# A change to a kernel

A Trainium2 kernel in raw Bass. Each change is traced through the code before it is run; then its result is given, and at the end why.

## The inputs

From the reference program:

~~~python
D_MODEL = 1024
BATCH = 1
SEQ = 512
DEPTH = 1
DEC_BATCH = 8
DEC_SEQ = 1
PAST_LEN = 2048
PAGE_SIZE = 128
HEAD_DIM = 64
N_HEADS = 8
N_KV_HEADS = 2
GROUP = N_HEADS // N_KV_HEADS
ATTN_WIDTH = N_HEADS * HEAD_DIM
KV_WIDTH = N_KV_HEADS * HEAD_DIM
POOL_WIDTH = D_MODEL - ATTN_WIDTH
POOL_WINDOWS = (2, 4, 8, 16)
POOL_GROUP = POOL_WIDTH // len(POOL_WINDOWS)
POOL_BUF = max(POOL_WINDOWS) - 1
IN_WIDTH = ATTN_WIDTH + 2 * KV_WIDTH + POOL_WIDTH
WINDOW = 128
ATTN_BLOCK = 128
N_BUCKETS = 32
MAX_EXACT = 16
REL_MAX_DIST = 128
N_EXPERTS = 32
TOP_K = 4
D_FF = D_MODEL
SWIGLU_LIMIT = 7.0
SWIGLU_ALPHA = 1.702
MOE_BLOCK = 128
EPS = 1e-6
NEG_INF = -1e30
kernel_name = "hybrid_swa_pool_moe_adaln_step"
_drawn_inputs = setup_inputs
def setup_inputs(seed: int = 0) -> dict:
    key = jax.random.key(seed)
    ks = jax.random.split(key, 26)
    def nrm(k, shape, scale):
        return jax.random.normal(k, shape, jnp.float32) * scale
    W_BUF = min(WINDOW, PAST_LEN)
    D = D_MODEL
    return {
        'x_prompt': nrm(ks[0], (BATCH, SEQ, D), 1.0),
        'x_sample': nrm(ks[1], (DEC_BATCH, DEC_SEQ, D), 1.0),
        'cache_k': nrm(ks[2], (DEPTH, DEC_BATCH, W_BUF, N_KV_HEADS, HEAD_DIM), 1.0),
        'cache_v': nrm(ks[3], (DEPTH, DEC_BATCH, W_BUF, N_KV_HEADS, HEAD_DIM), 1.0),
        'state_pool': nrm(ks[4], (DEPTH, DEC_BATCH, POOL_BUF, POOL_WIDTH), 1.0),
        'c_prompt': nrm(ks[5], (BATCH, D), 1.0),
        'c_sample': nrm(ks[6], (DEC_BATCH, D), 1.0),
        'rel_bias': nrm(ks[7], (N_BUCKETS, N_HEADS), 0.5),
        'norm_mix': 1.0 + nrm(ks[8], (DEPTH, D), 0.1),
        'w_ada': nrm(ks[9], (DEPTH, D, 6 * D), D ** -0.5),
        'b_ada': nrm(ks[10], (DEPTH, 6 * D), 0.02),
        'w_in': nrm(ks[11], (DEPTH, D, IN_WIDTH), D ** -0.5),
        'q_norm': 1.0 + nrm(ks[12], (DEPTH, HEAD_DIM), 0.1),
        'k_norm': 1.0 + nrm(ks[13], (DEPTH, HEAD_DIM), 0.1),
        'sinks': nrm(ks[14], (DEPTH, N_HEADS), 1.0),
        'w_pool': nrm(ks[15], (DEPTH, len(POOL_WINDOWS), POOL_GROUP, POOL_GROUP), POOL_GROUP ** -0.5),
        'pool_scale': 0.5 + nrm(ks[16], (DEPTH, POOL_WIDTH), 0.1),
        'w_out': nrm(ks[17], (DEPTH, D, D), D ** -0.5),
        'norm_ffn': 1.0 + nrm(ks[18], (DEPTH, D), 0.1),
        'w_router': nrm(ks[19], (DEPTH, D, N_EXPERTS), D ** -0.5),
        'b_router': nrm(ks[20], (DEPTH, N_EXPERTS), 0.01),
        'w1': nrm(ks[21], (DEPTH, N_EXPERTS, D, 2 * D_FF), D ** -0.5),
        'b1': nrm(ks[22], (DEPTH, N_EXPERTS, 2 * D_FF), 0.01),
        'w2': nrm(ks[23], (DEPTH, N_EXPERTS, D_FF, D), D_FF ** -0.5),
        'b2': nrm(ks[24], (DEPTH, N_EXPERTS, D), 0.01),
    }
def setup_inputs(seed=0):
    import zlib
    import numpy as np
    out = dict(_drawn_inputs(seed))
    spreads = {}
    factors = {'b1': 8.0, 'b2': 8.0}
    for name, (base, spread) in spreads.items():
        noise = np.random.default_rng([zlib.crc32(name.encode()), seed]).standard_normal(out[name].shape)
        drawn = base * np.exp(spread * noise) if base else spread * noise
        out[name] = __import__('jax').numpy.asarray(drawn.astype(out[name].dtype))
    for name, factor in factors.items():
        out[name] = (out[name] * factor).astype(out[name].dtype)
    return out
~~~

## The kernel

This version passes the check below. Parts that the changes do not touch are left out, as marked.

~~~python
from contextlib import ExitStack
import numpy as np
import concourse.bass as bass
from concourse import mybir
from concourse.alu_op_type import AluOpType as ALU
ACT = mybir.ActivationFunctionType
AX_X = mybir.AxisListType.X
F32, F32R, BF16, I32, U32 = (mybir.dt.float32, mybir.dt.float32r, mybir.dt.bfloat16, mybir.dt.int32,
                             mybir.dt.uint32)
P = 128
D = 1024
SEQ, NS = 512, 8
TOK = SEQ + NS
HD, NH, NKV, GROUP = 64, 8, 2, 4
# ... lines 15 to 20 left out
TP = SEQ // P
TT = TP + 1
ROWS = [P] * TP + [NS]
TURN = [0, 1, 2, TP, 3]
KC = D // P
# ... lines 26 to 65 left out
for after, unit in zip(FREED, LOADS[RING:]):
# ... lines 67 to 74 left out
    total, at = [0] * RING, {}
    for unit in LOADS:
        total[SLOT[unit]] += 16 * unit_dmas(*unit)
        at[unit] = total[SLOT[unit]]
# ... lines 79 to 86 left out
def build(nc, i, o):
    m = Record()
    m.i, m.o = i, o
    with ExitStack() as ctx:
# ... lines 91 to 97 left out
        def at(name, shape, dt, offset):
            return nc.alloc_sbuf_tensor_at(name, shape, dt, offset=offset)
# ... lines 100 to 104 left out
        m.bank = [ctx.enter_context(nc.psum_tensor(f"bank{b}", [P, 512], F32)) for b in range(8)]
        m.ident = small("ident", [P, P])
# ... lines 107 to 119 left out
        m.m8 = small("m8", [P, NH])
        m.negm = small("negm", [P, NH])
        m.esink = small("esink", [P, NH])
        m.den = small("den", [P, NH])
        m.rden = small("rden", [P, NH])
        m.sinks_bc = small("sinks_bc", [P, NH])
# ... lines 126 to 132 left out
        m.qsT = small("qsT", [P, NKV, NS, GROUP])
        m.bias64 = small("bias64", [64, P + 1])
        m.rec = small("rec_sb", [P, 4, BUF + 1])
        m.dTs = small("dTs", [P, 4, NS])
# ... lines 137 to 142 left out
            return t
        raw0 = (kept_end + 63) // 64 * 64
        SLOT_B = 2048 * 4
        m.raw = at("raw", [P, RING, 2048], F32, raw0)
        wproj0 = raw0 + 7 * SLOT_B
        m.w_in = at("w_in_sb", [P, KC, IN_W], F32, wproj0)
        m.w_out = at("w_out_sb", [P, KC, D], F32, wproj0)
        m.Kc = at("Kc", [P, NS, P], F32, raw0 + 6 * SLOT_B)
        m.relrep = at("relrep", [NE + 1, NH, P], F32, raw0 + 6 * SLOT_B)
        m.Vc = at("Vc", [P, NS, P], F32, raw0 + 6 * SLOT_B + 4096)
        H0 = raw0 + UNITS * SLOT_B
        s3 = raw0 + 3 * SLOT_B
        m.w_pool = at("w_pool_sb", [P, 4, P], F32, s3)
        m.sp = at("sp", [NS * BUF, PW], F32, s3 + 2048)
        m.spT = at("spT", [P, 4, NS, BUF], F32, s3 + 4096)
        m.oh_line = at("oh_line_sb", [NE + 1, 3 * P], F32, s3 + 6144)
        m.vrow = at("vrow", [12, P], F32, s3 + 7680)
        m.line = at("line", [P, NH, LINE], F32, raw0 + 4 * SLOT_B)
        m.bada = at("bada", [9, D], F32, raw0 + 4 * SLOT_B + 12288)
        m.crow = at("crow", [9, D], F32, raw0 + 4 * SLOT_B + 12288)
        m.xs = at("xs", [P, TT, D], F32, H0)
        m.hT = at("hT", [P, KC, TOK], F32, H0 + 20480)
        m.mixT = at("mixT", [P, KC, TOK], F32, H0 + 20480)
        m.zero = at("zero", [P, D], F32, H0 + 37120)
        m.qT = at("qT", [P, 4, TOK], F32, H0 + 37120)
        m.kT = at("kT", [P, NKV, TOK], F32, H0 + 45440)
        m.vt = at("vt", [P, TT, KVW], F32, H0 + 49600)
        m.U = at("U", [P, 4, BUF + SEQ], F32, H0 + 52160)
        m.Us = at("Us", [P, 4, NS], F32, H0 + 60608)
        m.xn = at("xn", [P, 2, D], F32, H0 + 60736)
        m.bias = at("bias", [P, NH, 2 * P], F32, H0 + 60736)
        m.gm_s = at("gm_s", [NS, D], F32, H0 + 60736)
        m.g2_s = at("g2_s", [NS, D], F32, H0 + 64832)
        m.bb = at("bb", [NE, 3 * D], F32, H0 + 68928)
        m.bb_lo = at("bb_lo", [NE, 3 * D], F32R, H0 + 68928)
        m.Pb = at("Pb", [P, NH, 2 * P], F32, H0 + 68928)
        m.zs = at("zs", [NS, 768], F32, H0 + 68928)
        m.KcT = at("KcT", [P, NS, P], F32, H0 + 68928)
        m.h2 = at("h2", [P, 2, D], F32, H0 + 68928)
        m.PT = at("PT", [P, 2, 512], F32, H0 + 77120)
        m.sT = at("sT", [P, 64], F32, H0 + 77120)
        m.P64 = at("P64", [64, P], F32, H0 + 77376)
        m.PTs = at("PTs", [P, 64], F32, H0 + 77888)
        m.attn = at("attn", [P, NH * HD], F32, H0 + 81216)
        m.sq = at("sq", [P, 640], F32, H0 + 83264)
        m.qn = at("qn", [P, 512], F32, H0 + 85824)
        m.kd = at("kd", [P, NKV, 2, HD], F32, H0 + 87872)
        m.la = at("la", [P, BUF + SEQ], F32, H0 + 83264)
        m.lb = at("lb", [P, BUF + SEQ], F32, H0 + 85376)
        m.dT = at("dT", [P, SEQ], F32, H0 + 87488)
        m.s2_s = at("s2_s", [NS, D], F32, H0 + 83264)
        m.bb_hi = at("bb_hi", [NE, 3 * D], F32R, H0 + 89600)
        m.gm_bc = at("gm_bc", [P, D], F32, H0 + 89600)
        m.g2_bc = at("g2_bc", [P, D], F32, H0 + 93696)
        m.s2_bc = at("s2_bc", [P, D], F32, H0 + 97792)
        m.nf = at("nf", [9, D], F32, H0 + 97792)
        m.mrow = at("mrow", [9, 2, 512], F32, H0 + 101888)
        m.ulast = at("ulast", [BUF, PW], F32, H0 + 101888)
        m.uslast = at("uslast", [NS, PW], F32, H0 + 81216)
        m.w_router = at("w_router_sb", [P, KC, NE], F32, H0 + 87488)
        m.oh_s = at("oh_s_sb", [NE + 1, P + 1], F32, H0 + 105984)
        m.relb = at("relb", [NE + 1, NH], F32, H0 + 106528)
        m.rel64 = at("rel64", [NE + 1, NS, NH], F32, H0 + 106560)
        m.kn = at("kn", [P, 2, KVW], F32, H0 + 105984)
        m.h2T = at("h2T", [P, KC, P], F32, H0 + 37120)
        m.junk = at("junk", [P, D], F32, H0 + 41216)
        r0 = H0 + 55936
        r_at = [r0]
        def rt(name, shape, dt=F32):
            t = at(name, shape, dt, r_at[0])
            r_at[0] += (int(np.prod(shape[1:])) * size[dt] + 31) // 32 * 32
            return t
        m.ones_b = rt("ones_b", [P, P], BF16)
        m.tri = rt("tri", [P, P], BF16)
        m.iota_e = rt("iota_e", [P, NE])
# ... lines 218 to 287 left out
        m.skew = dram("skew", [NH, P * LINE], F32)
# ... lines 289 to 297 left out
def head(nc, m):
    i, o, bank, sem = m.i, m.o, m.bank, m.sem
# ... lines 300 to 345 left out
    s.skew_out = signal("skew_out")
# ... lines 347 to 354 left out
    s.vt_ready = signal("vt_ready")
# ... lines 356 to 360 left out
    s.qk_ready = signal("qk_ready")
# ... lines 362 to 373 left out
    s.dTs_ready = signal("dTs_ready")
    s.pm_ready = signal("pm_ready")
    s.pm_done = signal("pm_done")
    s.pms_ready = signal("pms_ready")
    s.pms_done = signal("pms_done")
# ... lines 379 to 390 left out
    s.at_ev = signal("at_ev")
    s.kc_tr = signal("kc_tr")
    s.kcT_ready = signal("kcT_ready")
    s.qs_ready = signal("qs_ready")
    s.s_sc = signal("s_sc")
    s.s_scT = signal("s_scT")
# ... lines 397 to 405 left out
    s.mr_ready = signal("mr_ready")
# ... lines 407 to 431 left out
    s.ur_ready = signal("ur_ready")
# ... lines 433 to 440 left out
    ADA = 24
    CHUNKS = ADA // 2
    WHOLE = 8
    ada_bank = [bank[2 + c % 2] if c < 4 else bank[2] for c in range(CHUNKS)]
    def tok(t):
        return slice(t * P, t * P + ROWS[t])
    def load_unit(sp, e, p, u):
        if (p, u) in EARLY:
            raw, landed = m.early[p, u][:], m.early_in
        else:
            raw, landed = m.raw[:, SLOT[p, u], :], m.raw_in[SLOT[p, u]]
        if u >= W1_UNITS:
            f = 2 * (u - W1_UNITS)
            src = w2[ds(e), f * P:(f + 2) * P, :].rearrange("e (k p) n -> p (e k) n", k=2)
            sp.dma_start(raw.rearrange("p (k n) -> p k n", k=2), src).then_inc(landed, 16)
        elif ORDER[p] == "A":
            j = u // 4
            for kk in range(2):
                k = 2 * (u % 4) + kk
                src = w1[ds(e), k * P:(k + 1) * P, :].rearrange("e p (h c) -> p (e h) c", h=2)
                sp.dma_start(raw[:, kk * D:(kk + 1) * D].rearrange("p (h c) -> p h c", h=2),
                             src[:, :, j * 512:(j + 1) * 512]).then_inc(landed, 16)
        else:
            src = w1[ds(e), u * P:(u + 1) * P, :].rearrange("e p n -> p (e n)")
            sp.dma_start(raw, src).then_inc(landed, 16)
    m.load_unit = load_unit
    with nc.Block() as block:
        @block.sync
        def _(sp):
# ... lines 470 to 484 left out
            def store_mod(c):
                k, half = (c - 4) // 2, c % 2
                sp.wait_ge(s.mr_ready, c + 1)
# ... lines 488 to 490 left out
            for n in range(ADA_SLOTS):
                load_ada(n)
                load_x(n)
            for t in range(ADA_SLOTS, TT):
                load_x(t)
            sp.wait_ge(s.c_tr, 1)
            load_bada(0)
            for n in range(ADA_SLOTS, ADA):
                load_ada(n)
                if n == 7:
                    sp.dma_start(m.w_in[:], i["w_in"][0].rearrange("(k p) n -> p k n", p=P)).then_inc(s.win_in, 16)
                if n % 4 == 2:
                    sp.wait_ge(s.mr_ready, n // 2 - 1)
                    load_bada(n // 4)
                if n in (12, 14, 16, 18):
                    if n == 12:
                        sp.wait_ge(s.z_ready, TT)
                        sp.wait_ge(s.u_ready, 4)
                    k = n - 12
                    sp.dma_start(m.w_out[:, k:k + 2, :],
                                 i["w_out"][0, k * P:(k + 2) * P, :].rearrange("(k p) n -> p k n", p=P)
                                 ).then_inc(s.wout_in, 16)
                if n >= 14 and n % 2 == 0:
                    store_mod(n // 2 - 3)
            sp.wait_ge(s.bb_out, 32)
            sp.wait_ge(s.mod_out, 32)
            def load_bc(k, dst):
                sp.dma_start(dst[:], m.modd[k, NS:NS + 1, :].to_broadcast([P, D])).then_inc(s.bc_in, 16)
            sp.wait_ge(s.ada_used, ADA)
            load_bc(0, m.gm_bc)
            store_mod(9)
            store_mod(10)
            sp.wait_ge(s.mod_out, 16 * 7)
            load_bc(2, m.g2_bc)
            load_bc(1, m.s2_bc)
# ... lines 526 to 539 stand in the diff
            sp.wait_ge(s.ur_ready, 1)
            sp.dma_start(out_u, m.ulast[:]).then_inc(s.ulast_out, 16)
            def store_rows(t):
                n = TURN.index(t)
                sp.wait_ge(s.h2_ready, n + 1)
                sp.dma_start(m.h2d[tok(t), :], m.h2[0:ROWS[t], n % 2, :]).then_inc(h2_free[n % 2], 16)
                sp.dma_start(y_rows(o, t), m.xs[0:ROWS[t], t, :]).then_inc(m.x1_out, 16)
            for t in TURN[:3]:
                store_rows(t)
            sp.wait_ge(s.xo_ready, TT)
            for u in range(7, 9):
                load_unit(sp, 0, 0, u)
            sp.wait_ge(s.h2_tr, 2 * TT)
            for u in range(9, UNITS - 1):
                load_unit(sp, 0, 0, u)
            sp.wait_ge(m.x1_out, 3 * 16)
            load_unit(sp, 1, 1, 0)
            load_unit(sp, 1, *EARLY[0])
            sp.wait_ge(s.ulast_out, 16)
            sp.wait_ge(h2_free[0], 3 * 16)
            sp.wait_ge(h2_free[1], 2 * 16)
        @block.gpsimd
        def _(gp):
            gp.memset(m.ident[:], 0.0).then_inc(s.pad_ready, 1)
            gp.wait_ge(s.pad_ready, 1)
            gp.affine_select(out=m.ident[:], in_=m.ident[:], compare_op=ALU.not_equal, fill=1.0, base=0,
                             pattern=[[-1, P]], channel_multiplier=1).then_inc(s.ident_ready, 1)
            gp.wait_ge(s.ident_ready, 1)
            gp.memset(m.relb[NE:NE + 1, :], 1.0).then_inc(s.pad_ready, 1)
            for dst, src in ((m.relb[0:NE, :], i["rel_bias"]),
                             (m.rel64[0:NE], i["rel_bias"].unsqueeze(1).to_broadcast([NE, NS, NH])),
                             (m.rel64[NE:NE + 1], i["sinks"].unsqueeze(1).to_broadcast([1, NS, NH])),
                             (m.oh_line[:], i["oh_line"]), (m.oh_s[:], i["oh_s"]),
                             (m.sinks_bc[:], i["sinks"].to_broadcast([P, NH])),
                             (m.qn_bc[:], i["q_norm"].to_broadcast([P, HD])),
# ... lines 575 to 578 left out
                             (m.w_pool[:], i["w_pool"][0].rearrange("g k n -> k g n")),
# ... lines 580 to 599 left out
            gp.wait_ge(s.line_ready, NH)
            gp.dma_start(m.skew.rearrange("h (p n) -> p h n", n=LINE), m.line[:]).then_inc(s.skew_out, 16)
            gp.dma_start(m.Kc[:], ck.rearrange("b j g d -> j b (g d)")).then_inc(s.kv_in, 16)
            gp.dma_start(m.Vc[:], cv.rearrange("b j g d -> j b (g d)")).then_inc(s.kv_in, 16)
            gp.wait_ge(s.skew_out, 16)
            gp.wait_ge(s.x_tr, 2 * TT)
            for h in range(NH):
# ... lines 607 to 615 left out
            gp.wait_ge(s.qk_ready, TT)
            gp.wait_ge(s.vt_ready, TT)
            gp.dma_start(m.Kc[0:1, :, :], m.kn[0:NS, 1, :]).then_inc(s.newkv_in, 16)
# ... lines 619 to 709 left out
        def _(act):
# ... lines 711 to 756 left out
            for t in range(TT):
# ... lines 758 to 766 left out
                nc.scalar.copy(m.vt[0:R, t, :], zk[0:R, KVW:2 * KVW]).then_inc(s.vt_ready, 1)
                act.wait_ge(s.hss_ready, t + 1)
                if t:
                    act.wait_ge(s.qk_ready, t)
# ... lines 771 to 780 left out
            def exps(t):
# ... lines 782 to 785 left out
                for h in range(NH):
# ... lines 787 to 802 left out
            def take_attn(t):
                act.wait_ge(s.at_tr, t + 1)
                nc.scalar.copy(m.mixT[:, 0:4, tok(t)],
                               bank[3][:].rearrange("p (k n) -> p k n", k=4)).then_inc(s.at_ev, 1)
# ... lines 807 to 816 left out
            act.wait_ge(s.pms_ready, 1)
            for g in range(4):
                nc.scalar.activation(m.mixT[:, 4 + g, SEQ:TOK], bank[2][:, g * NS:(g + 1) * NS], ACT.Copy,
                                     scale=m.vecsT[:, 8 + g:9 + g]).then_inc(s.pms_done, 1)
# ... lines 821 to 883 left out
        def _(v):
# ... lines 885 to 894 left out
            def mod_row(c):
# ... lines 896 to 913 left out
                added.then_inc(s.mr_ready, 1)
# ... lines 915 to 929 left out
            v.tensor_copy(m.relrep[:], m.relb[:].unsqueeze(2).to_broadcast([NE + 1, NH, P])).then_inc(s.rel_ready, 1)
            mod_row(2)
            for h in range(NH):
# ... lines 933 to 963 left out
            for t in range(TT):
# ... lines 965 to 977 left out
                v.tensor_tensor(m.qn[0:R, :].rearrange("p (h d) -> p h d", d=HD),
                                zq[0:R, :].rearrange("p (h d) -> p h d", d=HD),
                                m.hrs[0:R, 0:NH].unsqueeze(2).to_broadcast([R, NH, HD]), ALU.mult).then_inc(s.qn_raw, 1)
                keys = m.kn[0:R, t // TP, :].rearrange("p (g d) -> p g d", d=HD)
                v.tensor_tensor(keys, zk[0:R, 0:KVW].rearrange("p (g d) -> p g d", d=HD),
                                m.hrs[0:R, NH:].unsqueeze(2).to_broadcast([R, NKV, HD]), ALU.mult).then_inc(s.kn_raw, 1)
                v.wait_ge(s.qn_raw, t + 1)
                v.tensor_tensor(m.qn[0:R, :].rearrange("p (h d) -> p h d", d=HD),
                                m.qn[0:R, :].rearrange("p (h d) -> p h d", d=HD),
                                m.qn_bc[0:R, :].unsqueeze(1).to_broadcast([R, NH, HD]), ALU.mult)
                v.wait_ge(s.kn_raw, 2 * t + 1)
                v.tensor_tensor(keys, keys, m.kn_bc[0:R, :].unsqueeze(1).to_broadcast([R, NKV, HD]),
# ... lines 990 to 992 left out
                v.tensor_copy(m.kd[0:R, :, 1, :], keys).then_inc(s.qk_ready, 1)
# ... lines 994 to 1002 left out
            for g, w in enumerate(WINDOWS):
                v.tensor_reduce(m.dTs[:, g, :], m.spT[:, g, :, BUF + 1 - w:], AX_X, ALU.add).then_inc(s.spool_step, 1)
            v.wait_ge(s.spool_step, 4)
            v.wait_ge(s.Us_ready, 1)
            v.tensor_tensor(m.dTs[:], m.dTs[:], m.Us[:], ALU.add).then_inc(s.spool_step, 1)
            v.wait_ge(s.spool_step, 5)
            for g, w in enumerate(WINDOWS):
                v.scalar_tensor_tensor(m.dTs[:, g, :], m.dTs[:, g, :], 1.0 / w, m.Us[:, g, :], ALU.mult,
                                       ALU.subtract).then_inc(s.dTs_ready, 1)
            def scores(t, banks):
                c0 = 0 if t else P
                if not t and 0 in banks:
                    v.wait_ge(s.bias_in, NH * 16)
# ... lines 1016 to 1028 left out
                step(v.tensor_reduce(m.m8[:], m.Pb[:, :, c0:], AX_X, ALU.max))
                step(v.tensor_tensor(m.m8[:], m.m8[:], m.sinks_bc[:], ALU.max))
                v.tensor_scalar(m.negm[:], m.m8[:], -1.0, None, ALU.mult)
                v.tensor_tensor(m.esink[:], m.sinks_bc[:], m.m8[:], ALU.subtract).then_inc(s.sm_ready, 1)
            def sums(t):
                v.wait_ge(s.e_ready, t + 1)
                step(v.tensor_tensor(m.den[:], m.den[:], m.esink[:], ALU.add))
                if t:
                    v.wait_ge(s.attn_ready, t)
                v.reciprocal(m.rden[:], m.den[:]).then_inc(s.o_ready, 1)
            def normed(t):
                v.wait_ge(s.o_ready, t + 1)
                v.wait_ge(s.pv_done, 4 * t + 4)
                if t:
                    v.wait_ge(s.at_tr, t)
                else:
                    v.wait_ge(s.new_out, 8 * 16)
                    v.wait_ge(s.us_tr, 1)
                v.tensor_tensor(m.attn[:].rearrange("p (h d) -> p h d", d=HD),
                                bank[3][:].rearrange("p (h d) -> p h d", d=HD),
                                m.rden[:].unsqueeze(2).to_broadcast([P, NH, HD]), ALU.mult).then_inc(s.attn_ready, 1)
            v.wait_ge(s.bb_out, 32)
            scores(0, range(4))
            maxima(0)
            for t in range(TP):
                if t + 1 < TP:
                    scores(t + 1, (0, 1))
                mod_row(2 * t + 4)
                if t + 1 < TP:
                    scores(t + 1, (2, 3))
                sums(t)
                if t + 1 < TP:
                    maxima(t + 1)
                normed(t)
                mod_row(2 * t + 5)
# ... lines 1064 to 1081 stand in the diff
            def sample_softmax():
                v.wait_ge(s.s_tr, 1)
                v.wait_ge(s.bias64_ready, 1)
                v.scalar_tensor_tensor(m.P64[:], bank[3][0:64, 0:P], HD ** -0.5, m.bias64[:, 0:P], ALU.mult,
                                       ALU.add).then_inc(s.s_soft, 1)
                v.wait_ge(s.s_soft, 1)
                v.tensor_reduce(m.s64[:, 0:1], m.P64[:], AX_X, ALU.max).then_inc(s.s_soft, 1)
                v.wait_ge(s.s_soft, 2)
                v.tensor_tensor(m.s64[:, 0:1], m.s64[:, 0:1], m.bias64[:, P:P + 1], ALU.max).then_inc(s.s_step, 1)
                v.wait_ge(s.s_step, 1)
                v.tensor_scalar(m.s64[:, 1:2], m.s64[:, 0:1], -1.0, None, ALU.mult).then_inc(s.s_step, 1)
                v.tensor_tensor(m.s64[:, 3:4], m.bias64[:, P:P + 1], m.s64[:, 0:1], ALU.subtract).then_inc(s.s_step, 1)
                v.wait_ge(s.s_exp, 2)
                v.tensor_tensor(m.s64[:, 2:3], m.s64[:, 2:3], m.s64[:, 3:4], ALU.add).then_inc(s.s_soft, 1)
                v.wait_ge(s.s_soft, 3)
                v.reciprocal(m.s64[:, 4:5], m.s64[:, 2:3]).then_inc(s.s_soft, 1)
                v.wait_ge(s.s_soft, 4)
                v.tensor_scalar(m.P64[:], m.P64[:], m.s64[:, 4:5], None, ALU.mult).then_inc(s.s_norm, 1)
            def sample_probs():
                v.wait_ge(s.s_ptr, 1)
                v.tensor_copy(m.PTs[:], bank[3][:, 0:64]).then_inc(s.s_pts, 1)
            def sample_rows():
                v.wait_ge(s.s_pv, 1)
                for half in range(2):
                    v.tensor_copy(m.mixT[64 * half:64 * half + 64, 0:4, SEQ:TOK],
                                  bank[3][0:64, 128:192].rearrange("p (b c a) -> p c b a", b=NS, a=2)[:, :, :, half]
                                  ).then_inc(s.s_mix, 1)
            def route(t):
                R, n = ROWS[t], TURN.index(t)
                v.wait_ge(s.rt_ready, n + 1)
                v.tensor_tensor(m.logits[0:R, t, :], bank[2][0:R, 0:NE], m.br_bc[0:R, :],
                                ALU.add).then_inc(s.logit_ready, 1)
                v.wait_ge(s.logit_ready, n + 1)
                step(v.max(m.v8[0:R, t, :], m.logits[0:R, t, :]))
                step(v.max_index(m.i8[0:R, t, :], m.v8[0:R, t, :], m.logits[0:R, t, :]))
                step(v.tensor_copy(m.idx[0:R, t, :], m.i8[0:R, t, 0:TOPK]))
                v.tensor_scalar(m.gmax[0:R, t:t + 1], m.v8[0:R, t, 0:1], -1.0, None, ALU.mult).then_inc(s.gate_in, 1)
                step(v.tensor_tensor(m.ohk[0:R, t], m.iota_e[0:R, :].unsqueeze(1).to_broadcast([R, TOPK, NE]),
                                     m.idx[0:R, t, :].unsqueeze(2).to_broadcast([R, TOPK, NE]), ALU.is_equal))
                with nc.allow_low_precision("counts up to 1"):
                    v.tensor_reduce(m.mask[0:R, t, :], m.ohk[0:R, t].rearrange("p k e -> p e k"), AX_X,
                                    ALU.add).then_inc(s.mask_ready, 1)
            def place():
                v.wait_ge(s.pos_ready, 1)
                v.tensor_tensor(m.posm[:].rearrange("p e t -> p t e"),
                                bank[3][:, 0:TT * NE].rearrange("p (t e) -> p t e", e=NE), m.mask[:],
                                ALU.mult).then_inc(s.dest_ready, 1)
            def gate_sum(t):
                R = ROWS[t]
                v.wait_ge(s.gate_exp, TURN.index(t) + 1)
                v.reciprocal(m.gsum[0:R, t:t + 1], m.gsum[0:R, t:t + 1]).then_inc(s.recip_ready, 1)
            def mixed(t):
                R, n = ROWS[t], TURN.index(t)
                gm, g2, s2 = (m.gm_bc, m.g2_bc, m.s2_bc) if t < TP else (m.gm_s, m.g2_s, m.s2_s)
                v.wait_ge(s.xo_ready, n + 1)
                if t in (0, TP):
                    v.wait_ge(s.bc_in if not t else s.bcs_in, 3 * 16)
                if n >= 2:
                    v.wait_ge(s.h2_tr, 2 * (n - 1))
                    v.wait_ge(h2_free[n % 2], 16 * (n // 2))
                parts = 2 if t < TP else 4
                for a in range(parts):
                    cs = slice(D // parts * a, D // parts * (a + 1))
                    out = bank[4 + 2 * (t % 2) + a][0:R, :] if t < TP else bank[3][32 * a:32 * a + R, 256:512]
                    done = v.tensor_tensor(m.h2[0:R, n % 2, cs], out, gm[0:R, cs], ALU.mult)
                step(done)
                v.tensor_tensor(m.xs[0:R, t, :], m.xs[0:R, t, :], m.h2[0:R, n % 2, :], ALU.add).then_inc(s.x1_ready, 1)
                v.wait_ge(s.rms2_ready, n + 1)
                v.reciprocal(m.rs2[0:R, t:t + 1], m.rs2[0:R, t:t + 1]).then_inc(s.rs2_ready, 1)
                v.wait_ge(s.rs2_ready, n + 1)
                step(v.scalar_tensor_tensor(m.h2[0:R, n % 2, :], m.xs[0:R, t, :], m.rs2[0:R, t:t + 1], g2[0:R, :],
# ... lines 1153 to 1158 stand in the diff
            v.wait_ge(s.r_init, 9)
            sample_rows()
            route(0)
            mixed(2)
            mixed(TP)
            route(1)
            gate_sum(0)
            route(2)
            gate_sum(1)
            gate_sum(2)
            mixed(3)
            route(TP)
            route(3)
            v.wait_ge(s.cnt_ready, 1)
            v.tensor_copy(m.cnt[:], bank[2][:, 192:192 + NE]).then_inc(s.routed_ready, 1)
            place()
            gate_sum(TP)
            gate_sum(3)
        @block.tensor
        def _(pe):
            mm, tr = nc.tensor.matmul, nc.tensor.transpose
            pe.wait_ge(s.ident_ready, 1)
            pe.wait_ge(s.vecs_in, 2 * 16)
            tr(bank[7][:, 0:12], m.vrow[:], m.ident[0:12, 0:12]).then_inc(s.vecs_tr, 1)
            pe.wait_ge(s.c_act, 1)
            for k in range(KC):
                last = tr(bank[6][:, 9 * k:9 * k + 9], m.crow[:, k * P:(k + 1) * P], m.ident[0:9, 0:9])
            last.then_inc(s.c_tr, 1)
            pe.wait_ge(s.cT_ready, 1)
            def ada(n):
                c, half = n // 2, n % 2
                pe.wait_ge(ada_in[n % ADA_SLOTS], 16 * (n // ADA_SLOTS + 1))
                if n >= WHOLE and half == 0 and c % 2:
                    pe.wait_ge(s.pm_done, (c - WHOLE // 2) // 2 + 1)
                if not half and c >= 2:
                    pe.wait_ge(s.mr_ready, c - 1 if c < 4 else c)
# ... lines 1195 to 1198 left out
            def turn_x(t):
                R = ROWS[t]
                pe.wait_ge(s.xn_ready, t + 1)
                for half in range(2):
                    if t:
                        pe.wait_ge((s.xT_act, s.xT_dve)[half], t)
                    for k in range(4):
                        c = 4 * half + k
                        last = tr(bank[half][:, k * P:k * P + R], m.xn[0:R, t % 2, c * P:(c + 1) * P],
                                  m.ident[0:R, 0:R])
                    last.then_inc(s.x_tr, 1)
            def turn_mod(c):
                pe.wait_ge(s.mr_ready, c + 1)
                for b in range(4):
                    last = tr(bank[7][:, (4 * c + b) * 9:(4 * c + b + 1) * 9], m.mrow[:, c % 2, b * P:(b + 1) * P],
                              m.ident[0:9, 0:9])
# ... lines 1215 to 1224 left out
            for h in range(NH):
# ... lines 1226 to 1235 left out
            def turn_qk(t):
                R = ROWS[t]
                pe.wait_ge(s.qk_ready, t + 1)
# ... lines 1239 to 1242 left out
                    pe.wait_ge(s.xT_act, TT)
                    pe.wait_ge(s.xT_dve, TT)
                for c in range(4):
                    tr(bank[0][:, c * P:c * P + R], m.qn[0:R, c * P:(c + 1) * P], m.ident[0:R, 0:R])
                for g in range(NKV):
                    last = tr(bank[1][:, g * P:g * P + R], m.kd[0:R, g, :, :].rearrange("p a d -> p (a d)"),
                              m.ident[0:R, 0:R])
                last.then_inc(s.qk_tr, 1)
            pe.wait_ge(s.win_in, 16)
            pe.wait_ge(s.bias64_ready, 1)
            for t in range(TT):
                R, b = ROWS[t], 4 + 2 * (t % 2)
                if t == 1:
                    pe.wait_ge(s.modT_ready, 1)
                if t == TP:
                    pe.wait_ge(s.h_ready, KC + 1)
                if t == TP:
                    pe.wait_ge(s.mr_ready, 4)
                    for k in range(KC):
                        for g in range(4):
                            last = mm(bank[3][32 * g:32 * g + R, 0:320], m.hT[:, k, tok(t)],
                                      m.w_in[:, k, 320 * g:320 * g + 320], start=(k == 0), stop=(k == KC - 1))
                    last.then_inc(s.z_ready, 1)
                    turn_qk(t - 1)
                    continue
                if t >= 2:
                    pe.wait_ge(s.qk_ready, t - 1)
                    pe.wait_ge(s.vt_ready, t - 1)
                for k in range(KC):
                    if not t:
                        pe.wait_ge(s.h_ready, k + 1)
                    mm(bank[b][0:R, :], m.hT[:, k, tok(t)], m.w_in[:, k, 0:512], start=(k == 0), stop=(k == KC - 1))
                    last = mm(bank[b + 1][0:R, 0:256], m.hT[:, k, tok(t)], m.w_in[:, k, 512:768], start=(k == 0),
                              stop=(k == KC - 1))
# ... lines 1277 to 1286 stand in the diff
                last.then_inc(s.u_ready, 1)
            turn_qk(TP)
            pe.wait_ge(s.us_rows, 2)
            for g in range(4):
                last = tr(bank[3][:, g * NS:(g + 1) * NS], m.uslast[:, g * P:(g + 1) * P], m.ident[0:NS, 0:NS])
            last.then_inc(s.us_tr, 1)
            pe.wait_ge(s.qT_ready, TT)
            for g in range(4):
                last = tr(bank[0][:, g * 120:(g + 1) * 120], m.sp[:, g * P:(g + 1) * P], m.ident[0:120, 0:120])
            last.then_inc(s.sp_tr, 1)
            def score(t):
                c0 = 0 if t else P
                pe.wait_ge(s.qT_ready, t + 1)
                pe.wait_ge(s.kT_ready, t + 1)
                for j in range(4):
                    if t:
                        pe.wait_ge(s.sc_used, 4 * (t - 1) + j + 1)
                    else:
                        pe.wait_ge(s.U_ready, j + 1)
                    g, odd = j // 2, j % 2
                    half = slice(64 * odd, 64 * odd + 64)
                    for a in range(2):
                        last = mm(bank[4 + j][:, a * 256 + c0:a * 256 + 256], m.qT[half, 2 * g + a, tok(t)],
                                  m.kT[half, g, t * P - P + c0:t * P + P], start=True, stop=True)
                    last.then_inc(s.sc_ready, 1)
            def turn_P(t, j):
                pe.wait_ge(s.p_ready, 4 * t + j + 1)
                if 4 * t + j >= 2:
                    pe.wait_ge(s.pt_ev, 4 * t + j - 1)
                else:
                    pe.wait_ge(s.spT_ready, 1)
                    pe.wait_ge(s.kT_ready, TT)
                for a in range(2):
                    for kb in range(0 if t else 1, 2):
                        last = tr(bank[j % 2][:, (2 * a + kb) * P:(2 * a + kb + 1) * P],
                                  m.Pb[:, 2 * j + a, kb * P:(kb + 1) * P], m.ident[:])
                last.then_inc(s.pt_tr, 1)
            def values(t, j):
                pe.wait_ge(s.pt_ev, 4 * t + j + 1)
                if not j:
                    if t:
                        pe.wait_ge(s.at_ev, t)
                    else:
                        pe.wait_ge(s.Us_ready, 1)
                for a in range(2):
                    h = 2 * j + a
                    g = h // GROUP
                    for kb in range(0 if t else 1, 2):
                        last = mm(bank[3][:, h * HD:(h + 1) * HD], m.PT[:, j % 2, (2 * a + kb) * P:(2 * a + kb + 1) * P],
                                  m.vt[:, t - 1 + kb, g * HD:(g + 1) * HD], start=(kb == (0 if t else 1)),
                                  stop=(kb == 1))
                last.then_inc(s.pv_done, 1)
            def turn_attn(t):
                pe.wait_ge(s.attn_ready, t + 1)
                for c in range(4):
                    last = tr(bank[3][:, c * P:(c + 1) * P], m.attn[:, c * P:(c + 1) * P], m.ident[:])
                last.then_inc(s.at_tr, 1)
            score(0)
            for t in range(TP):
                if t + 1 < TP:
                    score(t + 1)
                ada(4 * t + 8)
                turn_P(t, 0)
                if t:
                    turn_attn(t - 1)
                turn_P(t, 1)
                values(t, 0)
                ada(4 * t + 9)
                turn_P(t, 2)
                values(t, 1)
                turn_P(t, 3)
                pe.wait_ge(s.pooled, t + 1)
                pe.wait_ge(s.mr_ready, 2 * t + 5)
                mm(bank[2][:], m.w_pool[:, t, :], m.dT[:], start=True, stop=True).then_inc(s.pm_ready, 1)
                values(t, 2)
                ada(4 * t + 10)
                values(t, 3)
                ada(4 * t + 11)
            turn_attn(TP - 1)
            pe.wait_ge(s.newkv_in, 32)
# ... lines 1367 to 1394 stand in the diff
                    for g in range(NKV):
                        c = (b * NKV + g) * GROUP
                        last = mm(bank[3][0:64, 128 + c:128 + c + GROUP], m.Vc[:, b, g * HD:(g + 1) * HD],
                                  m.PTs[:, c:c + GROUP], start=True, stop=True)
                last.then_inc(s.s_pv, 1)
            def mix_out(t, first=0, end=KC):
                b = 4 + 2 * (t % 2)
                if t >= 2 and not first:
                    pe.wait_ge(s.x1_ready, t - 1)
                for k in range(first, end):
                    for half in range(2):
                        last = mm(bank[b + half][:], m.mixT[:, k, tok(t)], m.w_out[:, k, 512 * half:512 * half + 512],
                                  start=(k == 0), stop=(k == KC - 1))
                if end == KC:
# ... lines 1409 to 1414 stand in the diff
                                  m.w_out[:, k, 256 * g:256 * g + 256], start=(k == 0), stop=(k == KC - 1))
                last.then_inc(s.xo_ready, 1)
            def turn_h2(t):
                R, n = ROWS[t], TURN.index(t)
                pe.wait_ge(s.h2_ready, n + 1)
                if n:
                    pe.wait_ge(s.h2T_ready, 2 * n)
                else:
                    pe.wait_ge(s.ur_ready, 1)
                for half in range(2):
                    for k in range(4):
                        c = 4 * half + k
                        last = tr(bank[half][:, k * P:k * P + R], m.h2[0:R, n % 2, c * P:(c + 1) * P], m.ident[0:R, 0:R])
                    last.then_inc(s.h2_tr, 1)
            def router(t):
                R, n = ROWS[t], TURN.index(t)
                pe.wait_ge(s.h2T_ready, 2 * n + 2)
                pe.wait_ge(s.wr_in, 16)
                if n:
                    pe.wait_ge(s.logit_ready, n)
                for k in range(KC):
                    last = mm(bank[2][0:R, 0:NE], m.h2T[:, k, 0:R], m.w_router[:, k, :], start=(k == 0), stop=(k == KC - 1))
                last.then_inc(s.rt_ready, 1)
            def positions(t):
                n = TURN.index(t)
                pe.wait_ge(s.mask_ready, n + 1)
                pe.wait_ge(s.x1_ready, TURN.index(TP) + 1)
                for b in TURN[:n + 1]:
                    last = mm(bank[3][:, t * NE:(t + 1) * NE], (m.ones_b if b != t else m.tri)[:], m.mask[:, b, :],
# ... lines 1444 to 1454 stand in the diff
            sample_values()
            mix_out(2, 0, 4)
            router(0)
            mix_out(2, 4, KC)
            turn_h2(1)
            mix_samples()
            mix_out(3, 0, 2)
            router(1)
            mix_out(3, 2, 5)
            turn_h2(2)
            mix_out(3, 5, 7)
            router(2)
            mix_out(3, 7, KC)
            turn_h2(TP)
            positions(0)
            positions(1)
            positions(2)
            router(TP)
            for _ in range(20):
                mm(bank[4][:, 0:P], m.ident[:], m.ident[:], start=True, stop=True)
            turn_h2(3)
            positions(TP)
            router(3)
            pe.wait_ge(s.logit_ready, TT)
            pe.wait_ge(s.mask_ready, TT)
            for t in range(TT):
                last = mm(bank[2][:, 192:192 + NE], m.ones_b[:], m.mask[:, t, :], start=(t == 0), stop=(t == TP))
            last.then_inc(s.cnt_ready, 1)
            positions(3)
    return sems
def experts(nc, m):
    bank, i, o = m.bank, m.i, m.o
    sem = m.sem
    unit_used, gu_free = sem("unit_used"), sem("gu_free")
    gmin_ready, silu_ready, act_ready = sem("gmin_ready"), sem("silu_ready"), sem("act_ready")
# ... lines 1490 to 1549 left out
    with nc.Block() as block:
        @block.sync
        def _(sp):
            m.load_unit(sp, 1, *EARLY[1])
            sp.wait_ge(m.x1_last, 2 * 16)
            for unit in EARLY[2:]:
                m.load_unit(sp, 1, *unit)
            e = list(range(NE))
            for n in range(UNITS + 1, len(LOADS)):
# ... lines 1559 to 1565 left out
                m.load_unit(sp, e[p], p, u)
            def load_extra(x):
                ex = sp.value_load(m.eid[0:1, ds(x + NE)], min_val=0, max_val=NE - 1)
                for u in range(UNITS):
                    sp.wait_ge(unit_used, x * UNITS + (ALL_USED + u + 1 - UNITS))
                    m.load_unit(sp, ex, 0, u)
# ... lines 1572 to 2018 left out
        def _(pe):
            tr = nc.tensor.transpose
            def mm(out, lhsT, rhs, start=False, stop=False):
                return nc.tensor.matmul(out, lhsT, rhs, start=start, stop=stop, skip_group_check=True)
# ... lines 2023 to 2035 left out
            def turn_x(c, g, xg):
                k, n = x_place(c, g)
                b, k = (k // KC, k % KC)
                for n in range(n):
                    last = tr(bank[6][:, n * P:(n + 1) * P], xg[:, b, (k + n) * P:(k + n + 1) * P], m.ident[:])
# ... lines 2041 to 2051 left out
            def turn_act(c, h, before, lows):
# ... lines 2053 to 2057 left out
                for n in range(n):
                    last = tr(bank[7][:, n * P:(n + 1) * P], up[:, n * P:(n + 1) * P], m.ident[:])
# ... lines 2060 to 2187 left out
            def keep_busy(n):
                for _ in range(n):
                    mm(bank[7][:, 0:P], m.ident[:], m.ident[:], start=True, stop=True)
# ... lines 2191 to 2266 left out
OUTS = [("y_prompt", (1, SEQ, D)), ("y_sample", (NS, 1, D)), ("new_k_prompt", (1, 1, P, NKV, HD)),
        ("new_v_prompt", (1, 1, P, NKV, HD)), ("new_pool_prompt", (1, 1, BUF, PW)),
        ("new_k_sample", (1, NS, P, NKV, HD)), ("new_v_sample", (1, NS, P, NKV, HD)),
# ... lines 2270 to 2300 left out
        for half in range(2):
# ... lines 2302 to 2323 left out
~~~

## The check

Each version is built for the chip and then run in the instruction-level simulator with its race detector on. The run must end, and the outputs must be finite and agree with the reference within bounds. A version can fail by a data race, a semaphore race, a deadlock, NaN or inf, wrong values, a read of memory that it has not written, or a refusal by the build. The simulator fills memory that was never written with NaN and refuses most reads of bytes that still belong to an earlier tile. The race detector takes semaphore waits and drains, with what follows from them, as order. Queue order serves between TensorE's matmuls and transposes, except in the row-tile case below; on another engine it does not order a compute instruction's write after an earlier compute instruction's read, whatever the distance. It also counts as data races, when nothing orders them, two engines on one PSUM bank and 32-partition quadrant, reads included; two matmuls from different row tiles of one tiling mode into one bank and quadrant; and two Pool instructions in which different Q7 cores both read or both write the same 16 partitions, the cores being counted from each operand's start partition. A wait on an engine's compute instruction covers its earlier compute instructions. Most reads of SBUF or PSUM bytes last written under another tensor's name are refused, padding included.

## Change 1, to the kernel above

~~~diff
--- before.py
+++ after.py
@@ -526,14 +526,14 @@
             store_mod(11)
             for u in range(ADA_SLOTS):
                 load_unit(sp, 0, 0, u)
+            sp.wait_ge(s.skew_out, 16)
+            sp.wait_ge(s.mr_ready, CHUNKS)
+            load_unit(sp, 0, 0, 4)
+            load_unit(sp, 0, 0, 5)
             sp.wait_ge(s.pms_ready, 1)
             sp.wait_ge(s.dTs_ready, 4)
             sp.wait_ge(s.bias64_tr, 1)
             load_unit(sp, 0, 0, 3)
-            sp.wait_ge(s.skew_out, 16)
-            sp.wait_ge(s.mr_ready, CHUNKS)
-            load_unit(sp, 0, 0, 4)
-            load_unit(sp, 0, 0, 5)
             sp.wait_ge(s.s_pv, 1)
             load_unit(sp, 0, 0, 6)
             load_unit(sp, 0, 0, UNITS - 1)
@@ -1064,18 +1064,13 @@
             for half in range(2):
                 v.wait_ge(s.kc_tr, half + 1)
                 v.tensor_copy(m.KcT[:, 4 * half:4 * half + 4, :].rearrange("p k n -> p (k n)"),
-                              bank[4 + half][:]).then_inc(s.kcT_ready, 1)
+                              bank[6 + half][:]).then_inc(s.kcT_ready, 1)
             v.wait_ge(s.qT_ready, TT)
             for g in range(NKV):
                 for q in range(GROUP):
                     src = 64 * (q % 2)
                     v.tensor_copy(m.qsT[64 * g:64 * g + 64, g, :, q],
                                   m.qT[src:src + 64, 2 * g + q // 2, SEQ:TOK]).then_inc(s.qs_ready, 1)
-            v.wait_ge(s.s_sc, 1)
-            for g in range(NKV):
-                v.tensor_copy(m.sT[:].rearrange("p (b g q) -> p g b q", g=NKV, q=GROUP)[:, g],
-                              bank[6 + g][:, 0:64].rearrange("p (b g q) -> p g b q", g=NKV, q=GROUP)[:, g]
-                              ).then_inc(s.s_scT, 1)
             v.wait_ge(s.ur_tr, 1)
             v.wait_ge(s.mod_out, 8 * 16)
             v.tensor_copy(m.ulast[:], bank[0][0:BUF, :]).then_inc(s.ur_ready, 1)
@@ -1153,6 +1148,11 @@
                                             ALU.mult, ALU.mult))
                 v.tensor_tensor(m.h2[0:R, n % 2, :], m.h2[0:R, n % 2, :], s2[0:R, :], ALU.add).then_inc(s.h2_ready, 1)
             mixed(0)
+            v.wait_ge(s.s_sc, 1)
+            for g in range(NKV):
+                v.tensor_copy(m.sT[:].rearrange("p (b g q) -> p g b q", g=NKV, q=GROUP)[:, g],
+                              bank[1 - g][:, 0:64].rearrange("p (b g q) -> p g b q", g=NKV, q=GROUP)[:, g]
+                              ).then_inc(s.s_scT, 1)
             sample_softmax()
             sample_probs()
             mixed(1)
@@ -1277,10 +1277,10 @@
                 last.then_inc(s.z_ready, 1)
                 if t:
                     turn_qk(t - 1)
-            pe.wait_ge(s.vt_ready, TT)
             for g in range(4):
-                if not g:
-                    pe.wait_ge(s.qk_ready, TT)
+                if not g % 2:
+                    pe.wait_ge(s.vt_ready, 3 + g // 2)
+                    pe.wait_ge(s.qk_ready, 3 + g // 2)
                 for k in range(KC):
                     last = mm(bank[4 + g][:], m.w_in[:, k, 768 + g * P:768 + (g + 1) * P], m.hT[:, k, 0:SEQ],
                               start=(k == 0), stop=(k == KC - 1))
@@ -1367,28 +1367,30 @@
             pe.wait_ge(s.sc_used, 4 * TP)
             for half in range(2):
                 for b in range(4):
-                    last = tr(bank[4 + half][:, b * P:(b + 1) * P], m.Kc[:, 4 * half + b, :], m.ident[:])
+                    last = tr(bank[6 + half][:, b * P:(b + 1) * P], m.Kc[:, 4 * half + b, :], m.ident[:])
                 last.then_inc(s.kc_tr, 1)
             pe.wait_ge(s.pt_ev, 4 * TP)
             for g in range(4):
                 last = tr(bank[0][0:BUF, g * P:(g + 1) * P], m.U[:, g, SEQ:SEQ + BUF], m.ident[:])
             last.then_inc(s.ur_tr, 1)
-            pe.wait_ge(s.dTs_ready, 4)
-            pe.wait_ge(s.mr_ready, CHUNKS)
-            for g in range(4):
-                last = mm(bank[2][:, g * NS:(g + 1) * NS], m.w_pool[:, g, :], m.dTs[:, g, :], start=True, stop=True)
-            last.then_inc(s.pms_ready, 1)
-            pe.wait_ge(s.kcT_ready, 2)
-            pe.wait_ge(s.qs_ready, NH)
-            for b in range(NS):
-                for g in range(NKV):
-                    c = (b * NKV + g) * GROUP
-                    last = mm(bank[6 + g][:, c:c + GROUP], m.KcT[64 * g:64 * g + 64, b, :], m.qsT[64 * g:64 * g + 64, g, b, :],
-                              start=True, stop=True)
-            last.then_inc(s.s_sc, 1)
             pe.wait_ge(s.wout_in, 64)
             pe.wait_ge(s.pm_done, 4)
-            pe.wait_ge(s.pms_done, 4)
+            pe.wait_ge(s.at_ev, TP)
+            def sample_scores():
+                pe.wait_ge(s.dTs_ready, 4)
+                pe.wait_ge(s.mr_ready, CHUNKS)
+                for g in range(4):
+                    last = mm(bank[2][:, g * NS:(g + 1) * NS], m.w_pool[:, g, :], m.dTs[:, g, :], start=True, stop=True)
+                last.then_inc(s.pms_ready, 1)
+                pe.wait_ge(s.kcT_ready, 2)
+                pe.wait_ge(s.qs_ready, NH)
+                pe.wait_ge(s.ur_ready, 1)
+                for b in range(NS):
+                    for g in range(NKV):
+                        c = (b * NKV + g) * GROUP
+                        last = mm(bank[1 - g][:, c:c + GROUP], m.KcT[64 * g:64 * g + 64, b, :], m.qsT[64 * g:64 * g + 64, g, b, :],
+                                  start=True, stop=True)
+                last.then_inc(s.s_sc, 1)
             def sample_values():
                 pe.wait_ge(s.s_pts, 1)
                 for b in range(NS):
@@ -1409,6 +1411,7 @@
                     last.then_inc(s.xo_ready, 1)
             def mix_samples():
                 pe.wait_ge(s.s_mix, 2)
+                pe.wait_ge(s.pms_done, 4)
                 for k in range(KC):
                     for g in range(4):
                         last = mm(bank[3][32 * g:32 * g + NS, 256:512], m.mixT[:, k, tok(TP)],
@@ -1444,11 +1447,12 @@
                               start=(b == 0), stop=(b == t))
                 if n == TP:
                     last.then_inc(s.pos_ready, 1)
-            pe.wait_ge(s.kcT_ready, 2)
             mix_out(0)
+            sample_scores()
+            mix_out(1, 0, 5)
             pe.wait_ge(s.s_scT, NKV)
             tr(bank[3][0:64, 0:P], m.sT[:], m.ident[:]).then_inc(s.s_tr, 1)
-            mix_out(1)
+            mix_out(1, 5, KC)
             pe.wait_ge(s.s_norm, 1)
             tr(bank[3][:, 0:64], m.P64[:], m.ident[0:64, 0:64]).then_inc(s.s_ptr, 1)
             turn_h2(0)
~~~

### Trace

1. The diff, hunk by hunk.
 - Sync queue: `load_unit(sp, 0, 0, 4)` and `5`, with their waits on `skew_out` and `mr_ready`, move above unit 3 and its waits.
 - Vector: `KcT` is copied from `bank[6 + half]` instead of `bank[4 + half]`; the `sT` copies leave this place.
 - Vector: `wait_ge(s.s_sc, 1)` and the `sT` copies now stand after `mixed(0)`, reading `bank[1 - g]`.
 - PE, u projection: one wait for TT becomes waits for 3 and then 4 on `vt_ready` and `qk_ready`.
 - PE: cache transposes go to banks 6 and 7; pooled samples and sample scores become `sample_scores()`, with scores in banks 1 and 0. `pms_done` moves away, and `at_ev >= TP` and `ur_ready >= 1` are new.
 - PE: `mix_samples` waits for `pms_done`.
 - PE: the order becomes `mix_out(0)`, `sample_scores()`, `mix_out(1, 0, 5)`, transpose of `sT`, rest of `mix_out(1)`.

2. Units 4 and 5: who still uses those bytes? If the slots follow the unit numbers, they cover `raw0 + 4*SLOT_B` to `raw0 + 6*SLOT_B`. That holds `line`, then `bada` and `crow` at +12288. `line` leaves through the skew DMA, covered by `sp.wait_ge(s.skew_out, 16)`. `bada` is used by the mod rows, covered by `mr_ready >= CHUNKS` = 12. `crow` was transposed before `c_tr`, which sync waited for earlier. The dropped predecessors (`pms_ready`, `dTs_ready`, `bias64_tr`) concern `w_pool`, `sp`, `spT` and `oh_line` in slot 3, and they still precede unit 3.

3. Does sync deadlock? `pms_ready` now comes after `mix_out(0)`. That needs `wout_in`, `pm_done`, `at_ev` and `sc_used`, none of which comes from sync after this place. `bc_in` for `mixed(0)` was issued earlier. `mixed(2)` needs `h2_free[0] >= 16`, hence `store_rows(0)`, hence `s_pv`, which PE gives in `sample_values()` before `mix_out(2, 0, 4)`. No cycle is visible.

4. The u projection. Groups 0 and 1 write banks 4 and 5, last used by z tile t=2, where b = 4; three increments of `vt_ready` and `qk_ready` cover t = 0, 1, 2. Groups 2 and 3 write banks 6 and 7, used by t=3, covered by 4. Tile TP uses bank 3, and `turn_qk(TP)` still waits for `qk_ready >= TT`. The squares on ScalarE are left out, but `hrs` depends on them before `qn` is formed.

5. Cache transposes in banks 6 and 7. The last readers are the `scores` instructions, covered by `pe.wait_ge(s.sc_used, 4 * TP)`. `mix_out(1)` writes banks 6 and 7 next. It follows `sample_scores()`, whose `kcT_ready >= 2` says both vector copies are done. `mix_out(0)` uses banks 4 and 5, free since `sc_used`, so its lost `kcT_ready` wait costs nothing there. Its `mixT` inputs have `pm_done >= 4` and `at_ev >= TP`.

6. Scores in banks 1 and 0. For g=0 the operands start at partition 0 and write bank 1; for g=1 they start at 64 and write bank 0. The two row tiles thus stay in separate banks. `pt_ev >= 16` frees both from the P transposes, and `ur_ready >= 1` frees bank 0 from the `ulast` copy. The next writer is `turn_h2(0)`, after PE's `s_scT >= 2`. The `sT` copies read only columns of their own g, all of which are written, and together they fill all 64 columns.

7. Bank 2: `router(0)` writes columns 0 to 31, where ScalarE reads the pooled sample rows, and it comes before the new `pms_done` wait in `mix_samples`. Is that read finished? `router(0)` waits for `h2T_ready >= 2`. The printed vector code after `mixed` has no such increment, and GpSimd has no PSUM access, so it comes from ScalarE. Its code after the `pms_done` activations is left out; if the h2T copies stand there, the wait covers the reads. Nothing printed contradicts that.

8. The vector side: removing the early `s_sc` wait also removed an order between PE's reads and `mixed(0)`. What does `mixed(0)` write? First `m.h2[0:R, n % 2, cs]` with n = 0, cs = 0:512, then 512:1024. `h2` is `[P, 2, D]` at `H0 + 68928`, so half 0 covers bytes 68928 to 73024 past H0. `KcT` is `[P, NS, P]` F32 at `H0 + 68928`: 8*128*4 = 4096 bytes, the very same range. The first write covers `KcT` for b = 0 to 3, the second b = 4 to 7.

9. Who reads `KcT`? The score matmuls: `m.KcT[64 * g:64 * g + 64, b, :]`, b from 0 to 7, g from 0 to 1, sixteen in all. In the old order vector waited for `s.s_sc >= 1` before `mixed(0)`, and PE also placed the scores before `mix_out(0)`, so `xo_ready` itself followed them. Both orders are now gone.

10. Can another wait close it? Before the first h2 write, `mixed(0)` waits for `s.xo_ready >= 1` and `s.bc_in >= 48`. The first is incremented by the last matmul of `mix_out(0)`, which PE issues before `sample_scores()`. The second belongs to sync DMAs issued well before. The `n >= 2` waits are skipped. `mixed(0)` needs `rms2_ready` only after h2 is written and added into `xs`. Vector's earlier waits (`kc_tr`, `qT_ready`, `ur_tr`, `mod_out`) all concern earlier work. `ur_ready` orders vector before PE, the wrong direction. The new `s_sc` wait stands after `mixed(0)`.

11. The timing is close as well. When `xo_ready` becomes 1, PE goes on to four pooling matmuls and sixteen score matmuls while vector begins two 512-column multiplies over the same bytes. The Trainium skill's architecture page says the engines run in parallel unless a semaphore stands between them, and that unsynchronised access to the same memory is a hazard. Depending on speed, PE gets keys or products written under the name `h2`. The write after read is unordered on any schedule.

12. Remaining places. `sT` at +77120 overlaps `PT`, whose readers, the `values` matmuls, precede `s_sc` on PE. `P64` and `PTs` follow later in the same chain. h2 half 1 (73024 to 77120) does not meet `KcT`.

13. Weighing: the one fault found is `mixed(0)` writing `h2` half 0 over `KcT` with no order against the score matmuls. A refused read under another name is possible if vector wins, and wrong sample scores would follow, but the missing order exists on every schedule. The forecast is a data race in SBUF.

Verdict before the run: it fails with a data race (chance of passing: 4 in 100).

### Result

The version read memory that it had not written, or went out of bounds.

~~~text
RuntimeError: Attempt to read data for sbuf tensor KcT_110 (id: 67) accessed memory that's potentially conflicting with
  - h2_111 (line 99, 
~~~

## Trying a fix

Steps 8 to 10 found it: the refused read of `KcT_110` is a score matmul's, and `h2_111` is the tile `mixed(0)` writes there; the message is cut after "line 99". The repair must put `s_sc >= 1` before that write; the printed code shows no second case.

~~~diff
--- before.py
+++ after.py
@@ -1148,6 +1148,6 @@
                                             ALU.mult, ALU.mult))
                 v.tensor_tensor(m.h2[0:R, n % 2, :], m.h2[0:R, n % 2, :], s2[0:R, :], ALU.add).then_inc(s.h2_ready, 1)
+            v.wait_ge(s.s_sc, 1)
             mixed(0)
-            v.wait_ge(s.s_sc, 1)
             for g in range(NKV):
                 v.tensor_copy(m.sT[:].rearrange("p (b g q) -> p g b q", g=NKV, q=GROUP)[:, g],
~~~

`s_sc` is raised by the last of the sixteen score matmuls, so every `KcT` read precedes the first `h2` write, and the `sT` copies after `mixed(0)` stay covered. No deadlock appears: `sample_scores()` waits for `kcT_ready`, `qs_ready`, `ur_ready`, `dTs_ready` and `mr_ready`, all raised earlier on the vector queue. What remains is a hidden second fault, chiefly bank 2 in `router(0)`, which rests on the left-out ScalarE order. Passing is likely. Chance of passing: 88 in 100.

The patched version passed the check.

The run confirms that, with the wait for `s_sc` ahead of `mixed(0)`, the refusal is gone and no second fault showed; it was not run on a chip. The patch cures the fault. It gives up the overlap of `mixed(0)` with `sample_scores()` and keeps the other moves. The word "must" in the try is too strong: an offset for `KcT` that `h2` does not cover would also remove this conflict, if there is room for it. The forecast's bank 2 risk in `router(0)` rested on left-out lines and did not show.

## Why change 1 failed

The rule comes from the check's text: most reads of SBUF or PSUM bytes last written under another tensor's name are refused. Before the change two things protected these bytes: the vector engine's wait for `s_sc` stood ahead of `mixed(0)`, and PE issued the scores before `mix_out(0)`. A chip could be harmed too (not run): where the vector engine's writes come first, products serve as keys.

The trace in hindsight. Steps 8 to 11 reach the real cause, and their bytes, counts and waits recount correctly. The wrong step is 13. It says "A refused read under another name is possible if vector wins" and then ranks the missing order first, assuming that the race report precedes the refusal.

The printed code leaned the other way: after `xo_ready`, with `bc_in` arrived, no printed wait held the first `h2` write, while PE still had the pooling matmuls ahead of the scores. Step 11 described this overlap but did not carry it to which report comes first. The exact timing, and which report the simulator raises first when both apply, are not printed.

No second fault was named, and the patched version passed.

To carry over. When a consumer and its completion wait are moved past another engine's work, compare the byte ranges of the buffer still being read and of that work's outputs. Where they overlap, look for a wait, direct or through other waits, that puts the overwrite after the reads. If there is none and the overwrite is likely to come first, the report can be the refusal of a read under another name, as here, instead of a race report.
